# Low-part weight split of the gated-delta QKV phase moved from VectorE to GpSimd, with the Pool queue's state stores and unit loads re-sequenced around it

A Trainium2 kernel in raw Bass, reviewed for correctness before it was run.

## The reference

~~~python
import math
import jax, jax.numpy as jnp
from jax import lax
import numpy as np
D_MODEL = 1024
BATCH = 1
SEQ = 256
DEPTH = 2
DEC_BATCH = 8
DEC_SEQ = 1
PAST_LEN = 2048
PAGE_SIZE = 128
H_RET = 4
DK_RET = 128
DV_RET = 256
H_GDN = 4
DK_GDN = 128
DV_GDN = 256
CONV_W = 4
H_X = 4
HD_X = 256
N_MEM = 256
D_FF = 2816
CHUNK = 64
ROPE_BASE = 10000.0
EPS = 1e-6
RET_QK = H_RET * DK_RET
RET_V = H_RET * DV_RET
GDN_QK = H_GDN * DK_GDN
GDN_V = H_GDN * DV_GDN
CONV_DIM = 2 * GDN_QK + GDN_V
X_W = H_X * HD_X
_W_IN_SIZES = (RET_QK, RET_QK, RET_V, RET_V, CONV_DIM, GDN_V, H_GDN, H_GDN, X_W, 3 * D_MODEL)
W_IN_DIM = sum(_W_IN_SIZES)
W_IN_SPLITS = tuple(sum(_W_IN_SIZES[:i]) for i in range(1, len(_W_IN_SIZES)))
kernel_name = 'hybrid_retention_gdn_memory_decoder_step'
def rms_norm(x, gain=None):
    xf = x.astype(jnp.float32)
    y = xf * lax.rsqrt(jnp.mean(xf * xf, axis=-1, keepdims=True) + EPS)
    if gain is not None:
        y = y * gain.astype(jnp.float32)
    return y.astype(x.dtype)
def l2_normalize(x):
    return x * lax.rsqrt(jnp.sum(x * x, axis=-1, keepdims=True) + EPS)
def swiglu(x, w_in, w_out):
    gate, up = jnp.split(x @ w_in, 2, axis=-1)
    return (jax.nn.silu(gate) * up) @ w_out
def rotary(x, pos):
    half = x.shape[-1] // 2
    inv_freq = ROPE_BASE ** (-jnp.arange(half, dtype=jnp.float32) / half)
    ang = pos.astype(jnp.float32)[:, None] * inv_freq[None, :]
    cos = jnp.cos(ang)[:, None, :]
    sin = jnp.sin(ang)[:, None, :]
    x1, x2 = x[..., :half], x[..., half:]
    return jnp.concatenate([x1 * cos - x2 * sin, x1 * sin + x2 * cos], axis=-1)
def heads_first(t):
    return jnp.swapaxes(t, 1, 2)
def chunk_decay_scan(q, k, v, g, beta, s0):
    b_, h_, L, dk = q.shape
    dv = v.shape[-1]
    c = min(CHUNK, L)
    n = -(-L // c)
    pad = n * c - L
    if pad:
        q, k, v = (jnp.pad(t, ((0, 0), (0, 0), (0, pad), (0, 0))) for t in (q, k, v))
        g = jnp.pad(g, ((0, 0), (0, 0), (0, pad)))
        if beta is not None:
            beta = jnp.pad(beta, ((0, 0), (0, 0), (0, pad)))
    q, k, v = (t.reshape(b_, h_, n, c, t.shape[-1]) for t in (q, k, v))
    b = jnp.cumsum(g.reshape(b_, h_, n, c), axis=-1)
    causal = jnp.tril(jnp.ones((c, c), dtype=bool))
    decay = jnp.exp(jnp.where(causal, b[..., :, None] - b[..., None, :], -jnp.inf))
    attn = jnp.einsum('bhncd,bhnmd->bhncm', q, k) * decay
    q_dec = q * jnp.exp(b)[..., None]
    k_dec = k * jnp.exp(b[..., -1:] - b)[..., None]
    chunk_decay = jnp.exp(b[..., -1])
    if beta is None:
        xs = (q_dec, k_dec, v, attn, chunk_decay)
    else:
        beta = beta.reshape(b_, h_, n, c)[..., None]
        k_beta = k * beta
        strict = jnp.tril(jnp.ones((c, c), dtype=bool), -1)
        a = jnp.where(strict, jnp.einsum('bhncd,bhnmd->bhncm', k_beta, k) * decay, 0.0)
        rhs = jnp.concatenate([v * beta, k_beta * jnp.exp(b)[..., None]], axis=-1)
        sol = lax.linalg.triangular_solve(a, rhs, left_side=True, lower=True, unit_diagonal=True)
        xs = (q_dec, k_dec, sol[..., :dv], attn, chunk_decay, sol[..., dv:])
    xs = tuple(jnp.moveaxis(t, 2, 0) for t in xs)
    def step(s, inp):
        q_c, k_c, u_c, a_c, d_c = inp[:5]
        v_new = u_c if beta is None else u_c - jnp.einsum('bhcd,bhde->bhce', inp[5], s)
        o_c = jnp.einsum('bhcd,bhde->bhce', q_c, s) + jnp.einsum('bhcm,bhme->bhce', a_c, v_new)
        s = s * d_c[..., None, None] + jnp.einsum('bhcd,bhce->bhde', k_c, v_new)
        return s, o_c
    s_fin, o = lax.scan(step, s0.astype(jnp.float32), xs)
    o = jnp.moveaxis(o, 0, 2).reshape(b_, h_, n * c, dv)[:, :, :L]
    return o, s_fin
def retention_branch(q_raw, k_raw, v_raw, g_raw, pos, s0):
    bsz, L, _ = q_raw.shape
    f32 = jnp.float32
    q = rotary(q_raw.astype(f32).reshape(bsz, L, H_RET, DK_RET), pos)
    k = rotary(k_raw.astype(f32).reshape(bsz, L, H_RET, DK_RET), pos) * DK_RET ** -0.5
    v = v_raw.astype(f32).reshape(bsz, L, H_RET, DV_RET)
    log_gamma = jnp.log1p(-jnp.exp2(-5.0 - jnp.arange(H_RET, dtype=f32)))
    g = jnp.broadcast_to(log_gamma[None, :, None], (bsz, H_RET, L))
    o, s = chunk_decay_scan(heads_first(q), heads_first(k), heads_first(v), g, None, s0)
    o = heads_first(rms_norm(o)).reshape(bsz, L, RET_V)
    return (jax.nn.silu(g_raw.astype(f32)) * o).astype(q_raw.dtype), s
def gated_delta_branch(qkv_raw, z_raw, a_raw, b_raw, conv_buf, conv_w, a_log, dt_bias, norm_w, s0):
    bsz, L, _ = qkv_raw.shape
    f32 = jnp.float32
    full = jnp.concatenate([conv_buf.astype(qkv_raw.dtype), qkv_raw], axis=1)
    conv = sum(full[:, j:j + L] * conv_w[j] for j in range(CONV_W))
    new_buf = full[:, L:]
    qkv = jax.nn.silu(conv.astype(f32))
    q, k, v = jnp.split(qkv, [GDN_QK, 2 * GDN_QK], axis=-1)
    q = l2_normalize(q.reshape(bsz, L, H_GDN, DK_GDN)) * DK_GDN ** -0.5
    k = l2_normalize(k.reshape(bsz, L, H_GDN, DK_GDN))
    v = v.reshape(bsz, L, H_GDN, DV_GDN)
    beta = jax.nn.sigmoid(b_raw.astype(f32))
    g = -jnp.exp(a_log.astype(f32)) * jax.nn.softplus(a_raw.astype(f32) + dt_bias.astype(f32))
    o, s = chunk_decay_scan(heads_first(q), heads_first(k), heads_first(v),
                            jnp.swapaxes(g, 1, 2), jnp.swapaxes(beta, 1, 2), s0)
    o = rms_norm(heads_first(o), norm_w)
    z = z_raw.astype(f32).reshape(bsz, L, H_GDN, DV_GDN)
    o = (o * jax.nn.silu(z)).reshape(bsz, L, GDN_V)
    return o.astype(qkv_raw.dtype), s, new_buf
def memory_attention(q_raw, mem_k, mem_v):
    bsz, L, _ = q_raw.shape
    q = q_raw.reshape(bsz, L, H_X, HD_X)
    s = jnp.einsum('blhd,bmhd->bhlm', q, mem_k.astype(q.dtype)).astype(jnp.float32) * HD_X ** -0.5
    prob = jax.nn.softmax(s, axis=-1).astype(q.dtype)
    o = jnp.einsum('bhlm,bmhd->blhd', prob, mem_v.astype(q.dtype))
    return o.reshape(bsz, L, X_W)
def token_mixing(xn, pos, mem_k, mem_v, s_ret, s_gdn, conv_buf, p):
    bsz, L, _ = xn.shape
    r_q, r_k, r_v, r_g, g_qkv, g_z, g_a, g_b, m_q, gates = jnp.split(xn @ p['w_in'], W_IN_SPLITS, axis=-1)
    o_ret, s_ret = retention_branch(r_q, r_k, r_v, r_g, pos, s_ret)
    o_gdn, s_gdn, conv_buf = gated_delta_branch(g_qkv, g_z, g_a, g_b, conv_buf, p['gdn_conv_w'],
                                                p['gdn_a_log'], p['gdn_dt_bias'], p['gdn_norm'], s_gdn)
    o_mem = memory_attention(m_q, mem_k, mem_v)
    gate = jax.nn.sigmoid(gates.astype(jnp.float32)).astype(xn.dtype).reshape(bsz, L, 3, D_MODEL)
    merged = (gate[:, :, 0] * (o_ret @ p['w_branch_ret'])
              + gate[:, :, 1] * (o_gdn @ p['w_branch_gdn'])
              + gate[:, :, 2] * (o_mem @ p['w_branch_mem']))
    return merged @ p['w_out'], s_ret, s_gdn, conv_buf
def decoder_layer(x, pos, mem_k, mem_v, s_ret, s_gdn, conv_buf, p):
    h = x + 0.5 * rms_norm(swiglu(rms_norm(x, p['n_ffn1_pre']), p['ffn1_w_in'], p['ffn1_w_out']), p['n_ffn1_post'])
    m, s_ret, s_gdn, conv_buf = token_mixing(rms_norm(h, p['n_mix_pre']), pos, mem_k, mem_v,
                                             s_ret, s_gdn, conv_buf, p)
    h = h + rms_norm(m, p['n_mix_post'])
    h = h + 0.5 * rms_norm(swiglu(rms_norm(h, p['n_ffn2_pre']), p['ffn2_w_in'], p['ffn2_w_out']), p['n_ffn2_post'])
    return h, s_ret, s_gdn, conv_buf
def setup_inputs(seed: int = 0) -> dict:
    key = jax.random.key(seed)
    keys = iter(jax.random.split(key, 40))
    def nrm(shape, scale):
        return scale * jax.random.normal(next(keys), shape, jnp.float32)
    def gain(width=D_MODEL):
        return 1.0 + nrm((DEPTH, width), 0.02)
    a_log = jnp.log(jax.random.uniform(next(keys), (DEPTH, H_GDN), jnp.float32, 1.0, 16.0))
    dt = jnp.exp(jax.random.uniform(next(keys), (DEPTH, H_GDN), jnp.float32, math.log(1e-3), math.log(1e-1)))
    dt_bias = dt + jnp.log(-jnp.expm1(-dt))
    return {
        'x_prompt': nrm((BATCH, SEQ, D_MODEL), 1.0),
        'x_sample': nrm((DEC_BATCH, DEC_SEQ, D_MODEL), 1.0),
        'mem_prompt': nrm((BATCH, N_MEM, D_MODEL), 1.0),
        'state_ret': nrm((DEPTH, DEC_BATCH, H_RET, DK_RET, DV_RET), 0.5),
        'state_gdn': nrm((DEPTH, DEC_BATCH, H_GDN, DK_GDN, DV_GDN), 0.5),
        'state_conv': nrm((DEPTH, DEC_BATCH, CONV_W - 1, CONV_DIM), 1.0),
        'cache_mem_k': nrm((DEPTH, DEC_BATCH, N_MEM, H_X, HD_X), 1.0),
        'cache_mem_v': nrm((DEPTH, DEC_BATCH, N_MEM, H_X, HD_X), 1.0),
        'norm_ffn1_pre': gain(),
        'norm_ffn1_post': gain(),
        'ffn1_w_in': nrm((DEPTH, D_MODEL, 2 * D_FF), D_MODEL ** -0.5),
        'ffn1_w_out': nrm((DEPTH, D_FF, D_MODEL), D_FF ** -0.5),
        'norm_mix_pre': gain(),
        'norm_mix_post': gain(),
        'w_in': nrm((DEPTH, D_MODEL, W_IN_DIM), D_MODEL ** -0.5),
        'gdn_conv_w': nrm((DEPTH, CONV_W, CONV_DIM), 0.5),
        'gdn_a_log': a_log,
        'gdn_dt_bias': dt_bias,
        'gdn_norm': gain(DV_GDN),
        'norm_mem': gain(),
        'w_mem_k': nrm((DEPTH, D_MODEL, X_W), D_MODEL ** -0.5),
        'w_mem_v': nrm((DEPTH, D_MODEL, X_W), D_MODEL ** -0.5),
        'w_branch_ret': nrm((DEPTH, RET_V, D_MODEL), RET_V ** -0.5),
        'w_branch_gdn': nrm((DEPTH, GDN_V, D_MODEL), GDN_V ** -0.5),
        'w_branch_mem': nrm((DEPTH, X_W, D_MODEL), X_W ** -0.5),
        'w_out': nrm((DEPTH, D_MODEL, D_MODEL), D_MODEL ** -0.5),
        'norm_ffn2_pre': gain(),
        'norm_ffn2_post': gain(),
        'ffn2_w_in': nrm((DEPTH, D_MODEL, 2 * D_FF), D_MODEL ** -0.5),
        'ffn2_w_out': nrm((DEPTH, D_FF, D_MODEL), D_FF ** -0.5),
    }
def reference(x_prompt, x_sample, mem_prompt, state_ret, state_gdn, state_conv, cache_mem_k, cache_mem_v,
              norm_ffn1_pre, norm_ffn1_post, ffn1_w_in, ffn1_w_out, norm_mix_pre, norm_mix_post, w_in,
              gdn_conv_w, gdn_a_log, gdn_dt_bias, gdn_norm, norm_mem, w_mem_k, w_mem_v,
              w_branch_ret, w_branch_gdn, w_branch_mem, w_out, norm_ffn2_pre, norm_ffn2_post,
              ffn2_w_in, ffn2_w_out):
    f32 = jnp.float32
    dt = x_prompt.dtype
    bp, sp = x_prompt.shape[0], x_prompt.shape[1]
    ss = x_sample.shape[1]
    pos_prompt = jnp.arange(sp)
    pos_sample = PAST_LEN + jnp.arange(ss)
    hp, hs = x_prompt, x_sample
    ret_p, gdn_p, conv_p, mk_p, mv_p, ret_s, gdn_s, conv_s = ([] for _ in range(8))
    for l in range(DEPTH):
        p = dict(n_ffn1_pre=norm_ffn1_pre[l], n_ffn1_post=norm_ffn1_post[l],
                 ffn1_w_in=ffn1_w_in[l], ffn1_w_out=ffn1_w_out[l],
                 n_mix_pre=norm_mix_pre[l], n_mix_post=norm_mix_post[l], w_in=w_in[l],
                 gdn_conv_w=gdn_conv_w[l], gdn_a_log=gdn_a_log[l], gdn_dt_bias=gdn_dt_bias[l],
                 gdn_norm=gdn_norm[l], w_branch_ret=w_branch_ret[l], w_branch_gdn=w_branch_gdn[l],
                 w_branch_mem=w_branch_mem[l], w_out=w_out[l],
                 n_ffn2_pre=norm_ffn2_pre[l], n_ffn2_post=norm_ffn2_post[l],
                 ffn2_w_in=ffn2_w_in[l], ffn2_w_out=ffn2_w_out[l])
        mem_n = rms_norm(mem_prompt, norm_mem[l])
        mk = (mem_n @ w_mem_k[l]).reshape(bp, N_MEM, H_X, HD_X)
        mv = (mem_n @ w_mem_v[l]).reshape(bp, N_MEM, H_X, HD_X)
        hp, sr, sg, cb = decoder_layer(hp, pos_prompt, mk, mv,
                                       jnp.zeros((bp, H_RET, DK_RET, DV_RET), f32),
                                       jnp.zeros((bp, H_GDN, DK_GDN, DV_GDN), f32),
                                       jnp.zeros((bp, CONV_W - 1, CONV_DIM), dt), p)
        ret_p.append(sr)
        gdn_p.append(sg)
        conv_p.append(cb)
        mk_p.append(mk)
        mv_p.append(mv)
        hs, sr, sg, cb = decoder_layer(hs, pos_sample, cache_mem_k[l], cache_mem_v[l],
                                       state_ret[l], state_gdn[l], state_conv[l], p)
        ret_s.append(sr)
        gdn_s.append(sg)
        conv_s.append(cb)
    return (hp, hs,
            jnp.stack(ret_p).astype(dt), jnp.stack(gdn_p).astype(dt), jnp.stack(conv_p).astype(dt),
            jnp.stack(mk_p).astype(dt), jnp.stack(mv_p).astype(dt),
            jnp.stack(ret_s).astype(dt), jnp.stack(gdn_s).astype(dt), jnp.stack(conv_s).astype(dt))
_drawn_inputs = setup_inputs
def setup_inputs(seed=0):
    import zlib
    import numpy as np
    out = dict(_drawn_inputs(seed))
    spreads = {}
    factors = {'norm_ffn1_post': 2.808,
     'gdn_norm': 14.214,
     'norm_mem': 8.496,
     'norm_ffn2_pre': 3.942,
     'norm_ffn2_post': 5.615,
     'norm_mix_post': 2.921,
     'cache_mem_k': 4.51,
     'cache_mem_v': 3.493}
    for name, (base, spread) in spreads.items():
        noise = np.random.default_rng([zlib.crc32(name.encode()), seed]).standard_normal(out[name].shape)
        drawn = base * np.exp(spread * noise) if base else spread * noise
        out[name] = __import__('jax').numpy.asarray(drawn.astype(out[name].dtype))
    for name, factor in factors.items():
        out[name] = (out[name] * factor).astype(out[name].dtype)
    return out
~~~

## The kernel before

This version passed the check below.

Parts that the change does not touch are left out, as marked.

~~~python
from contextlib import ExitStack
import numpy as np
import concourse.bass as bass
from concourse import mybir
F32 = mybir.dt.float32
F32R = mybir.dt.float32r
ALU = mybir.AluOpType
ACT = mybir.ActivationFunctionType
AX = mybir.AxisListType
P = 128
L = 2
D = 1024
KT = D // P
SEQ, NS = 256, 8
T = SEQ + NS
FF = 2816
FT = FF // P
H = 4
DK, DV = 128, 256
NM = 256
CW = 4
PAST = 2048
EPS = 1e-6
GW = 2048
HKT = FT // 2
C_RQK, C_RV, C_RG, C_GQ, C_GZ, C_AB, C_MQ, C_GATE = 0, 1024, 2048, 3072, 5120, 6144, 6152, 7176
PHASES = [("mv", 4, 2), ("f1i", 22, 2), ("f1o", 16, 0), ("mk", 4, 2), ("mq", 4, 2),
          ("rqk", 4, 2), ("rv", 4, 2), ("x2", 8, 2), ("gq", 8, 2), ("rg", 4, 2), ("x0", 8, 2), ("gz", 4, 2),
          ("g1", 4, 2), ("b1", 4, 2), ("out", 4, 2), ("f2i", 22, 2), ("f2o", 16, 0)]
GROUPS = sum(p[1] for p in PHASES)
FIRSTS = sum(p[1] for p in PHASES if p[2])
# ... lines 32 to 35 left out
def plan():
    found, c, m, uses = {}, 0, 0, [0] * 4
    for k, (name, groups, tiles) in enumerate(PHASES):
        after = PHASES[k + 1][2] if k + 1 < len(PHASES) else None
        found[name] = Phase(name, groups, tiles, c, m, list(uses), 0 if after == tiles else 2)
        c += groups
        if tiles:
            m += groups
            for b in range(4):
                uses[b] += groups // 2 + (1 if groups % 2 and b < 2 else 0)
        else:
            for b in range(2):
                uses[b] += groups // 4
    return found, uses
PLAN, BANK_USES = plan()
STEPS = (["n1", "p1", "n2", "mkt0", "mkt1", "gab"]
# ... lines 52 to 61 left out
PAIR, AUX_USES = {}, [0, 0]
# ... lines 63 to 67 left out
NUNIT = 6 * NS
SRING = 3
MILESTONES = ("mem_split x1 sq1 ssq1 rt1 xn1 sqp1 rtp1 x2 sq2 ssq2 rt2 xn2 sqp2 rtp2 x3 sq3 ssq3 rt3 xn3 sqp3 rtp3 "
# ... lines 71 to 73 left out
              "conv_s gsq gqr gqk tail cso bcd gexp geb dm0 dm1 dme0 dme1 g_at0 g_at1 "
              "gvb gvn0d gsg gvb1 gvn1d gqd gS_out gof g2sq glr o_gdn ").split()
def build(nc, x_prompt, x_sample, mem_prompt, state_ret, state_gdn, state_conv, cache_mem_k, cache_mem_v,
          norms, w_mem_k, w_mem_v, w_in, gdn_conv_w, gdn_a_log, gdn_dt_bias, gdn_norm, branches, w_out,
# ... lines 78 to 81 left out
    with ctx:
        def sb(name, shape, dt=F32):
            return ctx.enter_context(nc.sbuf_tensor(name, shape, dt))
        def sem(name):
            return ctx.enter_context(nc.semaphore(name))
        x = sb("x", [P, KT, T])
        xh, xl = sb("xh", [P, KT, T], F32R), sb("xl", [P, KT, T], F32R)
        y = sb("y", [P, KT, T])
        raw = sb("raw", [P, 2, GW])
        wh, wl = sb("wh", [P, 2, GW], F32R), sb("wl", [P, 2, GW], F32R)
        mvn = sb("mvn", [P, 2, D])
        memr = sb("memr", [P, KT, NM])
        sring = sb("sring", [P, SRING, D])
        stg = sb("stg", [P, D])
        rot_tab = sb("rot_tab", [P, 4, T])
# ... lines 97 to 123 left out
        ZONE = 62976
        def at(name, offset, shape, dt=F32):
            with ExitStack() as own:
                if offset:
                    own.enter_context(nc.sbuf_tensor(name + "_below", [P, offset // 4], F32))
                return own.enter_context(nc.sbuf_tensor(name, shape, dt))
# ... lines 130 to 173 left out
        MS = 2048
# ... lines 175 to 186 left out
        proj = [ctx.enter_context(nc.psum_tensor(f"proj{b}", [P, 512], F32)) for b in range(4)]
        aux = [ctx.enter_context(nc.psum_tensor(f"aux{b}", [P, 2, 512], F32)) for b in range(2)]
        raw_loaded = [sem(f"raw_loaded{s}") for s in range(2)]
        up_loaded = [sem(f"up_loaded{s}") for s in range(2)]
        hi_done = [sem(f"hi_done{s}") for s in range(2)]
        split_done = [sem(f"split_done{s}") for s in range(2)]
        group_done = [sem(f"group_done{s}") for s in range(2)]
        first_done = sem("first_done")
# ... lines 195 to 199 left out
        aux_free = [sem(f"aux_free{b}") for b in range(2)]
        unit_loaded = [sem(f"unit_loaded{s}") for s in range(SRING)]
        unit_used = [sem(f"unit_used{s}") for s in range(SRING)]
        state_new = sem("state_new")
        state_kd = sem("state_kd")
# ... lines 205 to 213 left out
        M = {n: sem(n) for n in MILESTONES}
        block = ctx.enter_context(nc.Block())
        NBANK = BANK_USES
        HALF = GROUPS // 2
# ... lines 218 to 232 left out
        def each_group(e, l, name, body, after=None, groups=None):
            ph = PLAN[name]
            if after or groups:
                for g in groups or range(ph.groups):
                    body(ph, g // 4, g % 4)
                    if after:
                        after(g)
                return
            whole = (ph.groups - ph.peel) // 4
            if whole > 1:
                with e.Fori(0, whole) as i:
                    for u in range(4):
                        body(ph, i, u)
            else:
                whole = 0
            for g in range(4 * whole, ph.groups):
                body(ph, g // 4, g % 4)
        def passed(e):
            e.sem_inc(waits_passed, 1)
        def norm_wait(e, l, name, n):
            e.wait_ge(M[name], l * 3 + n)
        def start_at_one(e, sems):
            for s in sems:
                e.sem_inc(s, 1)
        def use(l, ph, i, u):
            return l * HALF + ph.c0 // 2 + 2 * i + u // 2
        def bank_use(l, ph, i, u, b):
            k = 2 * i + u // 2 if ph.tiles else i
            return l * NBANK[b] + ph.base[b] + k
        def step_of(name):
            return PAIR[name]
        def take(e, l, name):
            b, k = step_of(name)
            e.wait_ge(aux_full[b], l * AUX_USES[b] + k + 1)
            return aux[b]
        def release(e, name):
            e.sem_inc(aux_free[step_of(name)[0]], 1)
        def unit_wait(e, l, n):
            e.wait_ge(unit_loaded[n % SRING], 16 * (l * (NUNIT // SRING) + n // SRING + 1))
            return n % SRING
        @block.sync
        def _(sp):
            start_at_one(sp, split_done)
            for dst, src in [
                    (xnat[:, 0:2, :], x_prompt[0].rearrange("(t p) d -> p t d", p=P)),
                    (xnat[0:NS, 2, :], x_sample.rearrange("b s d -> (b s) d")),
                    (mnat[:], mem_prompt[0].rearrange("(t p) d -> p t d", p=P)),
                    (crow[:], gdn_conv_w.rearrange("l j c -> (l j) c")), (nrow[:], gdn_norm),
                    (ident[:], t_ident), (swap[:], t_swap), (tri[:], t_tri), (masks[:], t_masks),
                    (rot_tab[:], t_rot), (dec_tab[:], t_dec), (kdec_tab[:], t_kdec),
                    (alog[:], gdn_a_log.rearrange("l h -> (l h)").partition_broadcast(P).rearrange("p (l h) -> p l h", l=L)),
                    (dtb[:], gdn_dt_bias.rearrange("l h -> (l h)").partition_broadcast(P).rearrange("p (l h) -> p l h", l=L)),
            ] + [(grow[2 * k:2 * k + 2, :], n) for k, n in enumerate(norms)]:
                sp.dma_start(dst, src).then_inc(const_loaded, 16)
            def weight(l, name, i, u):
                def cols(w, off, width=256):
                    return w[l].rearrange("(k p) n -> p k n", p=P)[:, :, bass.ds(off, width)]
                g = 4 * i + u
                if name == "mv":
                    return [cols(w_mem_v, g * 256)]
                if name == "mk":
                    return [cols(w_mem_k, g * 256)]
                if name in ("f1i", "f2i"):
                    w = ffn_in[int(name[1]) - 1]
                    return [cols(w, g * P, P), cols(w, g * P + FF, P)]
                if name in ("f1o", "f2o"):
                    w = ffn_out[int(name[1]) - 1]
                    half = u % 2
                    return [w[l, half * HKT * P:(half + 1) * HKT * P].rearrange("(k p) n -> p k n", p=P)[
                        :, :, bass.ds((2 * i + u // 2) * P, P)]]
                if name in ("x0", "x2"):
                    b, off = int(name[1]), (2 * i + u // 2) * 256
                    return [cols(branches[b], off) if u % 2 else cols(w_in, off + C_GATE + b * D)]
                if name == "g1":
                    return [cols(w_in, g * 256 + C_GATE + D)]
                if name == "b1":
                    return [cols(branches[1], g * 256)]
                if name == "out":
                    return [cols(w_out, g * 256)]
                start = {"mq": C_MQ, "rqk": C_RQK, "rv": C_RV, "rg": C_RG, "gq": C_GQ, "gz": C_GZ}[name]
                return [cols(w_in, g * 256 + start)]
            def load(l, layer, name, ph, i, u, before=0):
                s = u % 2
                parts = weight(layer, name, i, u)
                sp.wait_ge(split_done[s], use(l, ph, i, u) + before + 1)
                passed(sp)
                k, n = parts[0].shape[1], parts[0].shape[2]
                if len(parts) == 2:
                    dst = raw[:, s, :].rearrange("p (k two n) -> p k two n", k=k, two=2)
                    sp.dma_start(dst[:, :, 0, :], parts[0]).then_inc(raw_loaded[s], 16)
                    sp.dma_start(dst[:, :, 1, :], parts[1]).then_inc(up_loaded[s], 16)
                else:
                    dst = raw[:, s, 0:k * n].rearrange("p (k n) -> p k n", k=k)
                    sp.dma_start(dst, parts[0]).then_inc(raw_loaded[s], 16)
            first = PLAN["mv"]
            for g in range(2):
                load(0, 0, "mv", first, 0, g)
            with sp.Fori(0, L) as l:
                for g in range(2, first.groups):
                    load(l, l, "mv", first, 0, g)
                for name, _, _ in PHASES[1:]:
                    each_group(sp, l, name, lambda ph, i, u, name=name: load(l, l, name, ph, i, u))
                for g in range(2):
                    load(l, (l + 1) % L, "mv", first, 0, g, HALF)
            for t in range(2):
                sp.wait_ge(pro_dve, 20 + t)
                sp.dma_start(y_prompt[0, t * P:(t + 1) * P], yout[:, t, :]).then_inc(out_stored, 16)
            sp.wait_ge(pro_dve, 22)
            sp.dma_start(y_sample.rearrange("b s d -> (b s) d"), yout[0:NS, 2, :]).then_inc(out_stored, 16)
            sp.wait_ge(out_stored, 16 * 3)
        @block.gpsimd
        def _(pool):
            start_at_one(pool, unit_used)
            def unit(l, n):
                s, k = n % SRING, n // SRING
                pool.wait_ge(unit_used[s], l * (NUNIT // SRING) + k + 1)
                if n - SRING >= 4 * NS:
                    pool.wait_ge(state_stored, (l * 2 * NS + (n - SRING - 4 * NS + 1)) * 16)
                if n < 4 * NS:
                    cache = cache_mem_k if n < 2 * NS else cache_mem_v
                    b, half = n % (2 * NS) // 2, n % 2
                    src = cache[l, b, half * P:(half + 1) * P].rearrange("m h d -> m (h d)")
                    dst = sring[:, s, :]
                else:
                    st = state_ret if n < 5 * NS else state_gdn
                    src = st[l, n % NS].rearrange("h k v -> k h v")
                    dst = sring[:, s, :].rearrange("p (h v) -> p h v", h=H)
                passed(pool)
                pool.dma_start(dst, src).then_inc(unit_loaded[s], 16)
            def store_state(l, n, to):
                pool.wait_ge(state_new, l * 2 * NS + (n - 4 * NS + 1))
                passed(pool)
                pool.dma_start(to[l, n % NS].rearrange("h k v -> k h v"),
                               sring[:, n % SRING, :].rearrange("p (h v) -> p h v", h=H)).then_inc(state_stored, 16)
            with pool.Fori(0, L) as l:
                passed(pool)
                pool.dma_start(wab[:], w_in[l].rearrange("(k p) n -> p k n", p=P)[:, :, C_AB:C_AB + 8]).then_inc(wab_loaded, 16)
                for n in range(SRING):
                    unit(l, n)
                pool.wait_ge(M["mvn"], l + 1)
                passed(pool)
                pool.dma_start(mv_p[l, 0].rearrange("(t p) h d -> p t (h d)", p=P), mvn[:]).then_inc(mv_stored, 16)
                pool.wait_ge(M["mkn1"], l + 1)
                passed(pool)
                pool.dma_start(mk_p[l, 0].rearrange("(t p) h d -> p t (h d)", p=P), mkn[:]).then_inc(mk_stored, 16)
                for n in range(SRING, 4 * NS + SRING):
                    unit(l, n)
                pool.wait_ge(M["rS_out"], l + 1)
                passed(pool)
                pool.dma_start(ret_p[l, 0].rearrange("h k v -> k h v"), stg[:].rearrange("p (h v) -> p h v", h=H)).then_inc(ret_stored, 16)
                for b in range(NS):
                    store_state(l, 4 * NS + b, ret_s)
                    unit(l, 4 * NS + b + SRING)
                pool.wait_ge(M["rof"], l + 1)
                passed(pool)
                pool.dma_start(scr[:], state_conv[l].rearrange("b j c -> (b j) c")).then_inc(scr_loaded, 16)
                pool.wait_ge(M["cso"], l + 1)
                passed(pool)
                pool.dma_start(conv_p[l, 0], cso[0:3, :]).then_inc(conv_stored, 16)
                passed(pool)
                pool.dma_start(conv_s[l].rearrange("b j c -> (b j) c"), cso[3:3 + 3 * NS, :]).then_inc(conv_stored, 16)
                pool.wait_ge(M["gS_out"], l + 1)
                passed(pool)
                pool.dma_start(gdn_p[l, 0].rearrange("h k v -> k h v"), stg[:].rearrange("p (h v) -> p h v", h=H)).then_inc(gdn_stored, 16)
                for b in range(NS):
                    store_state(l, 5 * NS + b, gdn_s)
                    if 5 * NS + b + SRING < NUNIT:
                        unit(l, 5 * NS + b + SRING)
                for s, n in ((mk_stored, 1), (mv_stored, 1), (ret_stored, 1), (gdn_stored, 1), (conv_stored, 2), (state_stored, 2 * NS)):
                    pool.wait_ge(s, (l + 1) * (16 * n))
                pool.wait_ge(M["ab_in"], l + 1)
        @block.tensor
        def _(pe):
            start_at_one(pe, aux_free + bank_free + group_done)
            pe.wait_ge(const_loaded, 16 * 21)
            for k in range(KT):
                if k >= 4:
                    pe.wait_ge(pro_dve, k - 3)
                for t in range(2):
                    pe.transpose(proj[k % 4][:, t * P:(t + 1) * P], xnat[:, t, k * P:(k + 1) * P], ident[:])
                pe.transpose(proj[k % 4][:, SEQ:T], xnat[0:NS, 2, k * P:(k + 1) * P], ident[0:NS, 0:NS]).then_inc(pro_pe, 1)
            pe.wait_ge(pro_mem, 1)
            for k in range(KT):
                pe.wait_ge(pro_dve, k + 5)
                for t in range(2):
                    mm = pe.transpose(proj[k % 4][:, t * P:(t + 1) * P], mnat[:, t, k * P:(k + 1) * P], ident[:])
                mm.then_inc(pro_pe, 1)
            pe.wait_ge(pro_dve, 13)
            for k in range(KT):
                mm = pe.transpose(proj[0][:, k * 16:k * 16 + 14], grow[0:14, k * P:(k + 1) * P], ident[0:14, 0:14])
            mm.then_inc(pro_pe, 1)
            pe.wait_ge(pro_dve, 14)
            for j in range(16):
# ... lines 426 to 438 left out
            def products(l, name, high, low, kind="", after=None, branch=None, groups=None):
                def group(ph, i, u):
                    s = u % 2
                    n = use(l, ph, i, u)
                    if branch and u % 2:
                        pe.wait_ge(M[branch], l + 1)
                    pe.wait_ge(split_done[s], n + 2)
                    if ph.tiles:
                        for t in range(2):
                            bank = 2 * s + t
                            pe.wait_ge(bank_free[bank], bank_use(l, ph, i, u, bank) + 1)
                            for k in range(KT):
                                if kind == "natural":
                                    o = proj[bank][:, 0:256]
                                    a, b_ = (m[:, k, t * P:(t + 1) * P] for m in (high, low))
                                    c, d = (m[:, s, k * 256:(k + 1) * 256] for m in (wh, wl))
                                else:
                                    hi_, lo_ = (low if isinstance(low, tuple) and u % 2 else high) if kind == "mix" else (high, low)
                                    a, b_ = (m[:, s, k * 256 + t * P:k * 256 + (t + 1) * P] for m in (wh, wl))
                                    c, d = hi_[:, k, :], lo_[:, k, :]
                                    o = proj[bank][:, 0:hi_.shape[2]]
# ... lines 460 to 463 left out
                    else:
                        bank = u // 2
                        o = proj[bank][:, 0:T]
                        if u % 2 == 0:
                            pe.wait_ge(bank_free[bank], bank_use(l, ph, i, u, bank) + 1)
                        for k in range(HKT):
                            kk = k + HKT * (u % 2)
                            a, b_ = (m[:, s, k * P:(k + 1) * P] for m in (wh, wl))
                            pe.matmul(o, a, high[:, kk, :], start=(kk == 0), stop=False)
                            pe.matmul(o, a, low[:, kk, :], start=False, stop=False)
# ... lines 474 to 489 left out
            with pe.Fori(0, L) as l:
# ... lines 491 to 496 left out
                ready("xn1")
                products(l, "f1i", xh, xl)
                pe.wait_ge(hidden, l * 2 * FT + FT)
                products(l, "f1o", hh, hl)
# ... lines 501 to 636 left out
                def read_state(b, n, slot, queries, banks, done):
                    pe.wait_ge(state_new, l * 2 * NS + n)
                    for h in range(H):
                        mm = pe.matmul(banks[h // 2][0:NS, (h % 2) * DV:(h % 2 + 1) * DV], queries[:, (b * H + h) * NS:(b * H + h + 1) * NS],
                                       sring[:, slot, h * DV:(h + 1) * DV], start=(b == 0 and h % 2 == 0), stop=(b == NS - 1 and h % 2 == 1))
                    mm.then_inc(unit_used[slot] if b + 1 < NS else done, 1)
                sums = aux[PAIR["rqs"][0]]
                def retain(b):
                    read_state(b, b + 1, (4 * NS + b) % SRING, qmask, [sums[:, 0], sums[:, 1]], aux_full[PAIR["rqs"][0]])
                def update_states(g):
                    if g:
# ... lines 648 to 651 left out
                    outer(f"rS{g}", g, g + 1, kdb_ret, vs)
                products(l, "gq", xh, xl, after=update_states)
                retain(NS - 1)
                def finish_retention(g):
# ... lines 656 to 789 left out
                def query_delta(b):
                    read_state(b, NS + b + 1, (5 * NS + b) % SRING, qmask_gdn, [delta_sums[:, 0], delta_sums[:, 1]],
                               aux_full[PAIR["gqs"][0]])
                products(l, "gz", xh, xl, after=update_delta)
                products(l, "g1", xh, xl, after=lambda g: update_delta(4 + g))
                query_delta(NS - 1)
                ready("gqv")
                turn(l, "gqt", [(j * NS, qout[:, j * P:(j + 1) * P]) for j in range(KT)])
                ready("gsqt")
                o = begin(l, "gmt")
                for h in range(H):
                    for dt in range(2):
                        mm = pe.matmul(o[:, 0, h * NS:(h + 1) * NS], ones[:], csum[:, 2 * h + dt, :], start=(dt == 0), stop=(dt == 1))
                end(mm, "gmt")
                ready("o_gdn")
                products(l, "b1", oh, ol)
                ready("merged")
                products(l, "out", mh, ml)
                total(l, "p2", "sqp2")
                total(l, "n3", "ssq3")
                ready("xn3")
                products(l, "f2i", xh, xl)
                pe.wait_ge(hidden, l * 2 * FT + 2 * FT)
                products(l, "f2o", hh, hl)
                total(l, "p3", "sqp3")
            for t in range(3):
                n = P if t < 2 else NS
                pe.wait_ge(M["x1"], L + 1)
                if t == 2:
                    pe.wait_ge(pro_dve, 20)
                for k in range(KT):
                    mm = pe.transpose(aux[t % 2][0:n, k // 4, (k % 4) * P:(k % 4 + 1) * P], x[:, k, t * P:t * P + n], ident[:])
                mm.then_inc(pro_pe, 1)
        ACT_TILES = 22 * 2 + 24
        GATE0 = {"f1i": 0, "x2": 22, "rg": 30, "x0": 38, "f2i": 46}
        SQ0 = {"f1o": 0, "out": 8, "f2o": 16}
        def tile_wait(e, l, ph, i, u, t):
            if ph.tiles and t == 0:
                e.wait_ge(first_done, l * FIRSTS + ph.m0 + 4 * i + u + 1)
            else:
                e.wait_ge(group_done[u % 2], use(l, ph, i, u) + 2)
            return 2 * (u % 2) + t if ph.tiles else u // 2
        def two_on(name, ph, i, u):
            k = [p[0] for p in PHASES].index(name)
            n = 2 * i + u // 2 + 1
            if isinstance(i, int) and 4 * i + u >= ph.groups - 2:
                k, n = (k + 1) % len(PHASES), 0
            name = PHASES[k][0]
            up = {"f1i": n, "f2i": 11 + n}.get(name)
            return GW if PHASES[k][2] else HKT * P, up
        @block.scalar
        def _(act):
            order = Order(act, order_act)
            start_at_one(act, gate_used + sq_used + conv_used)
            act.wait_ge(const_loaded, 16 * 21)
            act.wait_ge(pro_act, 1)
            order.fresh()
            for t in range(2):
                order(act.activation(stg[:], mnat[:, t, :], ACT.Square, accum_out=srs[:, t:t + 1]))
            order(act.activation(srs[:], srs[:], ACT.Sqrt, bias=epst[:], scale=1.0 / D))
            act.sem_inc(pro_act, 1)
            def split(l, slot, n, size, up=None):
                act.wait_ge(raw_loaded[slot], 16 * (n + 1))
                if up is not None:
                    act.wait_ge(up_loaded[slot], 16 * (l * 22 + up + 1))
                act.wait_ge(group_done[slot], n + 1)
                act.copy(wh[:, slot, 0:size], raw[:, slot, 0:size]).then_inc(hi_done[slot], 1)
            def stream(l, name, tile=None, after=None, groups=None):
                def body(ph, i, u):
                    if tile:
                        order.fresh()
                        tile(ph, i, u)
                    size, up = two_on(name, ph, i, u)
                    split(l, u % 2, use(l, ph, i, u) + 1, size, up)
                each_group(act, l, name, body, after, groups)
            def through(l, func, every=None):
                def tile(ph, i, u):
                    if every == "gate" and u % 2:
                        return
                    for t in range(1 if every == "first" else 2):
                        if every == "first":
                            n, slot = 2 * i + u // 2, u % 2
                            a = GATE0[ph.name] + 4 * i + u
                        else:
                            g = 4 * i + u if every is None else 2 * i + u // 2
                            n, slot = g, t
                            a = GATE0[ph.name] + 2 * g + t
                        bank = tile_wait(act, l, ph, i, u, t)
                        act.wait_ge(gate_used[slot], l * (ACT_TILES // 2) + GATE0[ph.name] // 2 + n + 1)
                        order(act.activation(gate[:, slot, :], proj[bank][:, 0:T], func))
# ... lines 880 to 890 left out
            def squares(l):
                def tile(ph, i, u):
                    if not ph.tiles and u % 2 == 0:
                        return
                    for t in range(2 if ph.tiles else 1):
# ... lines 896 to 909 left out
            for s in range(2):
                split(0, s, 0, GW)
            scale_memory(0)
            with act.Fori(0, L) as l:
# ... lines 914 to 943 left out
                tell("mvn")
                stream(l, "f1i", through(l, ACT.Silu, "first"))
                stream(l, "f1o", squares(l))
                order.fresh()
# ... lines 948 to 983 left out
                def conv_input(ph, i, u):
                    for t in range(2):
# ... lines 986 to 990 left out
                        act.sem_inc(conv_ready, 1)
                stream(l, "gq", conv_input)
                order.fresh()
                def inverse_root(src, steps, out, name):
                    for s, st in enumerate(steps):
                        o = take(act, l, st)
                        order(act.activation(out[:, 2 * s:2 * s + 2, :], o[:, :, 0:T], ACT.Ln, bias=epst[:], scale=src))
                        release(act, st)
                    order(act.activation(out[:, 0:2 * len(steps), :], out[:, 0:2 * len(steps), :], ACT.Exp, scale=-0.5))
                    tell(name)
                ready("rof")
# ... lines 1002 to 1078 left out
                scale_memory((l + 1) % L)
                stream(l, "f2i", through(l, ACT.Silu, "first"))
                stream(l, "f2o", squares(l))
                order.fresh()
                root("p3", "rtp3")
        @block.vector
        def _(dve):
# ... lines 1086 to 1090 left out
            order(dve.memset(ones[:], 1.0))
            order(dve.memset(full[:], 0.0))
            order(dve.memset(gb[:], 0.0))
            dve.sem_inc(pro_act, 1)
            dve.wait_ge(const_loaded, 16 * 21)
            for k in range(KT):
                dve.wait_ge(pro_pe, k + 1)
                order(cp(x[:, k, :], proj[k % 4][:, 0:T]))
                dve.sem_inc(pro_dve, 1)
            dve.wait_ge(pro_act, 2)
            order(dve.reciprocal(srs[:], srs[:]))
            for t in range(2):
                order(ts_(mnat[:, t, :], mnat[:, t, :], srs[:, t:t + 1], None, ALU.mult))
            dve.sem_inc(pro_mem, 1)
            for k in range(KT):
                dve.wait_ge(pro_pe, k + 9)
                order(cp(memr[:, k, :], proj[k % 4][:, 0:NM]))
                dve.sem_inc(pro_dve, 1)
            dve.wait_ge(pro_pe, 17)
            order(cp(gains[:], proj[0][:, 0:KT * 16].rearrange("p (k n) -> p k n", n=16)[:, :, 0:14]))
            dve.sem_inc(pro_dve, 1)
            dve.wait_ge(pro_pe, 18)
            order(cp(convw[:], proj[1][:, 0:P].rearrange("p (j n) -> p j n", n=8)))
            dve.sem_inc(pro_dve, 1)
            dve.wait_ge(pro_pe, 19)
            order(cp(gng[:], proj[2][:, 0:4].rearrange("p (j n) -> p j n", n=2)))
            dve.sem_inc(pro_dve, 1)
            dve.sem_inc(M["x_half"], 1)
            dve.sem_inc(M["x1"], 1)
            def split(l, slot, n, size):
                dve.wait_ge(hi_done[slot], n + 1)
                dve.tensor_sub(wl[:, slot, 0:size], raw[:, slot, 0:size], wh[:, slot, 0:size].bitcast(F32)).then_inc(split_done[slot], 1)
            def stream(l, name, tile=None, after=None, groups=None, first=None):
                def body(ph, i, u):
                    if tile:
                        order.fresh()
                        tile(ph, i, u)
                    if first:
                        first(4 * i + u)
                    size, _ = two_on(name, ph, i, u)
                    split(l, u % 2, use(l, ph, i, u) + 1, size)
                each_group(dve, l, name, body, after, groups)
                order.fresh()
            def parts(high, low, src):
                order(cp(high, src))
                order(tt(low, src, high.bitcast(F32), ALU.subtract))
            def hidden_tile(l, first):
                def tile(ph, i, u):
                    j = 4 * i + u
                    bank = tile_wait(dve, l, ph, i, u, 1)
                    dve.wait_ge(gate_ready, l * ACT_TILES + GATE0[ph.name] + j + 1)
                    order(tt(tmpf[:], proj[bank][:, 0:T], gate[:, u % 2, :], ALU.mult))
                    dve.sem_inc(bank_free[bank], 1)
                    dve.sem_inc(gate_used[u % 2], 1)
                    parts(hh[:, j, :], hl[:, j, :], tmpf[:])
                    dve.sem_inc(hidden, 1)
                return tile
            def result_tile(l, gain, done):
                def tile(ph, i, u):
                    if not ph.tiles and u % 2 == 0:
                        return
                    for t in range(2 if ph.tiles else 1):
                        j = 2 * (4 * i + u) + t if ph.tiles else 2 * i + u // 2
                        slot = t if ph.tiles else u // 2
                        bank = tile_wait(dve, l, ph, i, u, t)
                        dve.wait_ge(sq_ready, l * 24 + SQ0[ph.name] + j + 1)
                        order(ts_(y[:, j, :], proj[bank][:, 0:T], gl[:, j, gain:gain + 1], None, ALU.mult))
                        order(tt(acc[:], acc[:], sqt[:, slot, :], ALU.add))
                        dve.sem_inc(bank_free[bank], 1)
                        dve.sem_inc(sq_used[slot], 1)
                        if isinstance(i, int) and j == KT - 1:
                            dve.sem_inc(M[done], 1)
                return tile
            def copy_tile(l, out):
                def tile(ph, i, u):
                    for t in range(2):
                        bank = tile_wait(dve, l, ph, i, u, t)
                        dst = out(4 * i + u, t)
                        order(cp(dst, proj[bank][:, 0:dst.shape[-1]]))
                        dve.sem_inc(bank_free[bank], 1)
                return tile
# ... lines 1172 to 1199 left out
            for s in range(2):
                split(0, s, 0, GW)
            split_memory(1)
            with dve.Fori(0, L) as l:
# ... lines 1204 to 1214 left out
                def read_rows(banks, dst, last):
                    dve.sem_inc(unit_used[last % SRING], 1)
                    for z in range(2):
                        order(cp(dst[:, z * 512:(z + 1) * 512], banks[z][0:NS, :]))
# ... lines 1219 to 1258 left out
                stream(l, "mv", groups=(3,))
                stream(l, "f1i", hidden_tile(l, True))
                order(dve.memset(acc[:], 0.0))
                stream(l, "f1o", result_tile(l, 1, "sqp1"))
# ... lines 1263 to 1352 left out
                release(dve, "smo")
                dve.sem_inc(unit_used[(4 * NS - 1) % SRING], 1)
                tell("sov")
                w = 2 * 4 * NS + 1
# ... lines 1357 to 1428 left out
                def update_states(g):
                    if g + 1 < NS:
                        one_row(g + 1, kdb_ret, ks_ret)
                    unit_wait(dve, l, 4 * NS + g)
                    update(f"rS{g}", (4 * NS + g) % SRING, lambda h: float(np.exp(np.log1p(-2.0 ** (-5 - h)))))
                one_row(0, kdb_ret, ks_ret)
                stream(l, "gq", conv_tile, after=update_states)
                tell("conv_p")
                o = take(dve, l, "rqs")
# ... lines 1438 to 1584 left out
                def update_delta(b):
                    unit_wait(dve, l, 5 * NS + b)
                    update(f"gx{b}", (5 * NS + b) % SRING, lambda h: egb[:, h * NS + b:h * NS + b + 1])
                def finish_prompt(g):
                    if g < 3:
# ... lines 1590 to 1635 left out
                split_memory(l + 2)
                stream(l, "f2i", hidden_tile(l, False))
                order(dve.memset(acc[:], 0.0))
                stream(l, "f2o", result_tile(l, 5, "sqp3"))
# ... lines 1640 to 1648 left out
def launch_arrays(inputs):
# ... lines 1650 to 1654 left out
    for k in range(7):
        size = 2 << k
        same = i[:, None] // size == i[None, :] // size
        masks[:, k] = same & (i[:, None] % size < size // 2) & (i[None, :] % size >= size // 2)
    f32 = np.float32
    inv = (f32(10000.0) ** (-np.arange(64, dtype=f32) / f32(64))).astype(f32)
# ... lines 1661 to 1672 left out
NORMS = ["norm_ffn1_pre", "norm_ffn1_post", "norm_mix_pre", "norm_mix_post", "norm_ffn2_pre", "norm_ffn2_post", "norm_mem"]
OUTS = [(1, SEQ, D), (NS, 1, D), (L, 1, H, DK, DV), (L, 1, H, DK, DV), (L, 1, 3, 16 * P),
        (L, 1, NM, H, DV), (L, 1, NM, H, DV), (L, NS, H, DK, DV), (L, NS, H, DK, DV), (L, NS, 3, 16 * P)]
def program(nc, aps):
    a = aps
    outs = [nc.dram_tensor(f"out_{k}", s, F32, kind="ExternalOutput").ap() for k, s in enumerate(OUTS)]
# ... lines 1679 to 1684 left out
def kernel(**inputs):
# ... lines 1686 to 1689 left out
    for name, a in list(inputs.items()) + list(launch_arrays(inputs).items()):
        arrays[name] = np.ascontiguousarray(a)
        aps[name] = nc.dram_tensor(name, arrays[name].shape, F32, kind="ExternalInput").ap()
    program(nc, aps)
    r = run_bass_kernel_spmd(nc, [arrays], core_ids=[0])
    return tuple(r.results[0][f"out_{k}"] for k in range(len(OUTS)))
~~~

## The change

During the "gq" phase VectorE is busy with convolution tiles and retention state updates. The change therefore moves that phase's eight `wl = raw - wh` subtractions to the GpSimd queue through a new `remainder` helper. `two_on` moves up so that both queues can use it, and the VectorE stream skips its own split when the phase is "gq". On the Pool queue each state-unit load is deferred by one step, so that a wait for a freed ring slot does not hold back the next subtraction.

~~~diff
--- before.py
+++ after.py
@@ -269,8 +269,16 @@
             e.sem_inc(aux_free[step_of(name)[0]], 1)
         def unit_wait(e, l, n):
             e.wait_ge(unit_loaded[n % SRING], 16 * (l * (NUNIT // SRING) + n // SRING + 1))
             return n % SRING
+        def two_on(name, ph, i, u):
+            k = [p[0] for p in PHASES].index(name)
+            n = 2 * i + u // 2 + 1
+            if isinstance(i, int) and 4 * i + u >= ph.groups - 2:
+                k, n = (k + 1) % len(PHASES), 0
+            name = PHASES[k][0]
+            up = {"f1i": n, "f2i": 11 + n}.get(name)
+            return GW if PHASES[k][2] else HKT * P, up
         @block.sync
         def _(sp):
             start_at_one(sp, split_done)
             for dst, src in [
@@ -363,8 +371,13 @@
                 pool.wait_ge(state_new, l * 2 * NS + (n - 4 * NS + 1))
                 passed(pool)
                 pool.dma_start(to[l, n % NS].rearrange("h k v -> k h v"),
                                sring[:, n % SRING, :].rearrange("p (h v) -> p h v", h=H)).then_inc(state_stored, 16)
+            def remainder(l, ph, g):
+                slot, n = g % 2, use(l, ph, 0, g) + 1
+                size, _ = two_on("gq", ph, 0, g)
+                pool.wait_ge(hi_done[slot], n + 1)
+                pool.tensor_sub(wl[:, slot, 0:size], raw[:, slot, 0:size], wh[:, slot, 0:size].bitcast(F32)).then_inc(split_done[slot], 1)
             with pool.Fori(0, L) as l:
                 passed(pool)
                 pool.dma_start(wab[:], w_in[l].rearrange("(k p) n -> p k n", p=P)[:, :, C_AB:C_AB + 8]).then_inc(wab_loaded, 16)
                 for n in range(SRING):
@@ -380,10 +393,13 @@
                 pool.wait_ge(M["rS_out"], l + 1)
                 passed(pool)
                 pool.dma_start(ret_p[l, 0].rearrange("h k v -> k h v"), stg[:].rearrange("p (h v) -> p h v", h=H)).then_inc(ret_stored, 16)
                 for b in range(NS):
+                    remainder(l, PLAN["gq"], b)
                     store_state(l, 4 * NS + b, ret_s)
-                    unit(l, 4 * NS + b + SRING)
+                    if b:
+                        unit(l, 4 * NS + b - 1 + SRING)
+                unit(l, 4 * NS + NS - 1 + SRING)
                 pool.wait_ge(M["rof"], l + 1)
                 passed(pool)
                 pool.dma_start(scr[:], state_conv[l].rearrange("b j c -> (b j) c")).then_inc(scr_loaded, 16)
                 pool.wait_ge(M["cso"], l + 1)
@@ -828,16 +844,8 @@
                 e.wait_ge(first_done, l * FIRSTS + ph.m0 + 4 * i + u + 1)
             else:
                 e.wait_ge(group_done[u % 2], use(l, ph, i, u) + 2)
             return 2 * (u % 2) + t if ph.tiles else u // 2
-        def two_on(name, ph, i, u):
-            k = [p[0] for p in PHASES].index(name)
-            n = 2 * i + u // 2 + 1
-            if isinstance(i, int) and 4 * i + u >= ph.groups - 2:
-                k, n = (k + 1) % len(PHASES), 0
-            name = PHASES[k][0]
-            up = {"f1i": n, "f2i": 11 + n}.get(name)
-            return GW if PHASES[k][2] else HKT * P, up
         @block.scalar
         def _(act):
             order = Order(act, order_act)
             start_at_one(act, gate_used + sq_used + conv_used)
@@ -1127,9 +1135,10 @@
                         tile(ph, i, u)
                     if first:
                         first(4 * i + u)
                     size, _ = two_on(name, ph, i, u)
-                    split(l, u % 2, use(l, ph, i, u) + 1, size)
+                    if name != "gq":
+                        split(l, u % 2, use(l, ph, i, u) + 1, size)
                 each_group(dve, l, name, body, after, groups)
                 order.fresh()
             def parts(high, low, src):
                 order(cp(high, src))
~~~

## The check

The check is the build for the chip, then a run in the instruction-level simulator with its race detector on. The run must end, and the outputs must be finite and agree with the reference within bounds. The ways it can end:

A. it passes
B. a data race: two accesses to the same memory (SBUF, PSUM or DRAM) that nothing orders, a PSUM bank conflict among them
C. a semaphore race: a wait that different increments can meet, or an increment or clear that is not ordered with a wait and can change what the wait sees
D. deadlock or hang: instructions wait on each other for ever, whether the build finds the cycle, the simulator stops, or the run times out
E. NaN or inf turns up in an output or on the way
F. wrong values: finite, but they differ from the reference by more than the check allows
G. a read of memory that was never written or still holds another tile's data, or an access out of bounds
H. the build refuses the kernel: no space, an operand or instruction that the hardware rules do not allow, or a check of the builder such as low-precision accumulation
I. the chip stops the program with an error

## The review, before the run

**Split pipeline.** `remainder` uses `use(l, ph, 0, g) + 1`, which is `l*HALF + c0//2 + g//2 + 1`. That equals the old index with `i = g//4, u = g%4`. The slot `g % 2` matches, and the size is `GW` for all eight groups, because "rg" also has two tiles. DVE drops exactly eight `split_done` increments and Pool adds eight.

**Access to `wl`, `raw`, `wh`.** Pool waits for `hi_done`. ACT raises it after `raw_loaded` and `group_done[slot] >= n + 1`, so PE has finished the old `wl`. SP reloads `raw`, and PE reads `wl`, only after `split_done`. This is safe.

**`split_done` with two producers.** Each Pool increment follows DVE's last one through PE, `group_done`, ACT and `hi_done`. DVE's first one in "rg" follows Pool's last by the same route. These increments are ordered.

**Deadlock.** `remainder(b)` needs PE group b, which needs `remainder(b-2)`. `store_state(b)` needs `update(b)`, which needs unit 32+b. Units 32 to 34 load before the loop, and later ones load two iterations before use. Unit 35 at b=1 needs `retain(0)`, which PE runs after group 1 and which waits for `state_new` 1. No cycle appears. The visible DVE `update_states` does not tell `rS_out`, and the old code already needed it before unit 35, so it very probably precedes "gq".

**GpSimd operands.** All are in SBUF and none in PSUM. An F32R output from Pool is new, and a builder refusal is a small risk. The fp32 subtraction should give the same values.

**`state_stored`: the place deserving least trust.** Every state store increments this one semaphore by 16. `unit` waits for `(l * 2 * NS + (n - SRING - 4 * NS + 1)) * 16` before overwriting a ring slot that a store may still be reading.

Before the change, `store_state(4*NS+b)` was followed by `unit(4*NS+b+SRING)`. With l=0 and b=0, one store had been issued and the wait was for 16. Every wait equalled the total issued, so only full completion could meet it.

After the change, the order is `store_state(l, 4 * NS + b, ret_s)` and then `unit(l, 4 * NS + b - 1 + SRING)`. At b=1:
- Stores 32 and 33 have both been issued, so up to 32 increments may arrive.
- `unit(35)` waits for `(35 - 3 - 32 + 1) * 16 = 16`.
- Nothing on Pool waits for store 32 before issuing store 33. `remainder(1)` waits for `hi_done`, and `store_state` waits for `state_new`.

Eight increments from each store, or all sixteen from store 33, can meet that wait. Unit 35 then loads into slot 35 % 3 = 2, the slot store 32 is reading. `unit_used` covers only PE's read in `retain(0)`, not the DMA's read.

The same one-store lag occurs at b=1 to 7 in both layers. Only the trailing `unit(42)` is exact, waiting for 128 with eight stores issued. The "DMA: Bandwidth & Descriptors" page of the Trainium skill says that DMA engines finish independently, that completion is not FIFO per issuing engine, and that two in-flight DMAs sharing a semaphore can satisfy an early threshold together.

The rest of the kernel avoids this shape. `raw_loaded`, `up_loaded` and `unit_loaded` are split per slot, and the visible waits on other shared DMA semaphores are for full totals. The GDN loop keeps store b followed by unit b+3, so its wait stays exact.

A repair is either to issue the deferred `unit` before `store_state(b)`, after checking for cycles, or to keep one `state_stored` semaphore per ring slot. The values may be right in a simulation that retires these DMAs in order, but a race detector should reject the ambiguous wait.

Chances: A 17%, B 9%, C 64%, D 4%, E 0.5%, F 1%, G 0.5%, H 3.5%, I 0.5%.

Forecast: C

## The result

The version failed with a semaphore race.

~~~text
SemaphoreRace: Pool (I-1194) waits for semaphore $136 state_stored >= 16, which can be met by Pool (I-1182) (incremented it to 16) and also by Pool (I-1189) (incremented it to 32): on hardware the wait may pass after either.
~~~

## The repair

A later version passed the same check. Against the failing version:

~~~diff
--- before.py
+++ after.py
@@ -389,21 +389,21 @@
                 passed(pool)
                 pool.dma_start(mk_p[l, 0].rearrange("(t p) h d -> p t (h d)", p=P), mkn[:]).then_inc(mk_stored, 16)
                 for n in range(SRING, 4 * NS + SRING):
                     unit(l, n)
                 pool.wait_ge(M["rS_out"], l + 1)
                 passed(pool)
                 pool.dma_start(ret_p[l, 0].rearrange("h k v -> k h v"), stg[:].rearrange("p (h v) -> p h v", h=H)).then_inc(ret_stored, 16)
                 for b in range(NS):
                     remainder(l, PLAN["gq"], b)
-                    store_state(l, 4 * NS + b, ret_s)
                     if b:
                         unit(l, 4 * NS + b - 1 + SRING)
+                    store_state(l, 4 * NS + b, ret_s)
                 unit(l, 4 * NS + NS - 1 + SRING)
                 pool.wait_ge(M["rof"], l + 1)
                 passed(pool)
                 pool.dma_start(scr[:], state_conv[l].rearrange("b j c -> (b j) c")).then_inc(scr_loaded, 16)
                 pool.wait_ge(M["cso"], l + 1)
                 passed(pool)
                 pool.dma_start(conv_p[l, 0], cso[0:3, :]).then_inc(conv_stored, 16)
                 passed(pool)
                 pool.dma_start(conv_s[l].rearrange("b j c -> (b j) c"), cso[3:3 + 3 * NS, :]).then_inc(conv_stored, 16)
~~~

## Why

**The lines.** Every state store raises one shared semaphore: `.then_inc(state_stored, 16)` in `store_state`. Before `unit` reloads a ring slot that a state store may still be reading, it waits for `(l * 2 * NS + (n - SRING - 4 * NS + 1)) * 16`. That wait means "the store out of this slot has finished". A later store that is issued before the wait runs, and is not held behind the earlier one's completion, can supply part of that count.

**Before the change.** The loop ran `store_state(l, 4 * NS + b, ret_s)` and then `unit(l, 4 * NS + b + SRING)`. In layer 0, `b + 1` stores had been issued and the wait was for `16 * (b + 1)`. The wait equalled the total issued, so only full completion could meet it.

**After the change.** The load was put off by one trip but stayed behind the store: `store_state(l, 4 * NS + b, ret_s)`, then under `if b:` the call `unit(l, 4 * NS + b - 1 + SRING)`. The count of stores issued is still `b + 1`, while the wait has dropped to `16 * b`.

The trip that the tool names can be counted out:
- The formula gives 16 only for l=0 and n=35, which is the `unit` call at b=1.
- Stores 32 (b=0) and 33 (b=1) have been issued by then.
- They are the increments "to 16" and "to 32" in the message, and the wait is `state_stored >= 16`.

Between the two stores Pool waits only for `hi_done` and `state_new`. `hi_done` is raised by ACT. `state_new`, by its uses, announces new states. Neither says that store 32 has completed, so increments of store 33 may count toward the wait before store 32 has finished.

By the same arithmetic the waits for b=2 to 7, and those of layer 1, lag by one store too. The tool reports only the first.

**The repair.** It moves `store_state(l, 4 * NS + b, ret_s)` below the deferred `unit`. In layer 0, at trip b only `b` stores have then been issued and the wait is `16 * b`, so it is exact again. From b=1 on, store b is issued after that wait has passed, so at most one store is in flight at each of this loop's waits. This restores the ordering and does not merely quiet the checker.

The trailing `unit(l, 4 * NS + NS - 1 + SRING)` was already exact: n=42 waits for 128 with eight stores issued. So was the GDN loop, which the change left alone. Its first wait, for n=43, is 144 with nine stores issued.

The deferral survives the repair. Pool still issues `remainder` for trip b before it waits for store b-1 to finish.

**Not involved.** Nothing in the repair touches `remainder`, the move of `two_on`, or the `if name != "gq"` guard. The later version passed with all three in place, so the subtraction on GpSimd and its `split_done` increments were not at fault.

**Not settled.** The run stopped at the first ambiguous wait. It does not show whether the failing version would have given wrong numbers. Nor is any timing shown, so the gain from the offload and the cost of issuing store b later are unknown.

## On a chip

The early pass can happen on a chip: the skill's DMA page says the 16 engines finish independently and that two DMAs in flight sharing one semaphore can meet a threshold before the first has landed. By the code, the load of unit 35 could then be issued while store 32 is still reading slot 2. Whether the bytes are overwritten before they are read is not shown, since both are Pool DMAs over the same 128 partitions and the page says that within one queue of one engine an earlier descriptor has finished reading when a later one completes.

## The review in hindsight

The review was right, and the deciding step was to count stores issued against the wait in both versions: "Every wait equalled the total issued" before, and after, at b=1, "Stores 32 and 33 have both been issued" against a wait of 16. The tool's message shows the same: a wait for 16 that can be met after the count goes to 16 or to 32. It then ruled out anything in between by noting that "Nothing on Pool waits for store 32 before issuing store 33".

It separated the exact waits from the ambiguous ones, naming the trailing unit 42 and the GDN loop as sound. Its first suggested repair, to "issue the deferred `unit` before `store_state(b)`", is the repair that passed.

Two points are put more firmly than the notes bear. The review lets "all sixteen from store 33" meet the wait, though by the notes all 16 engines post an increment for each Pool DMA, and an engine's increment lands only after every earlier write from that engine; the case of eight from each store stands. It also says that unit 35 "then loads into slot 35 % 3 = 2, the slot store 32 is reading", without weighing that both DMAs sit on the Pool queue, where on one engine an earlier descriptor has finished reading when a later one completes. Both points concern the chip and do not touch the forecast.

## What to carry to other kernels

When a change delays or reorders a wait on a semaphore that several DMAs raise, recount at each wait how many increments have been issued and compare that with the threshold. If more have been issued than the wait asks for, a later DMA can help to satisfy it before the one that was meant has finished, unless something else orders the two. Either keep the wait ahead of the issue of the next DMA on that semaphore, as the repair here does, or make it wait for the total issued, checking in either case that the change closes no cycle of waits, or give each in-flight slot its own semaphore, as the skill's DMA page advises.
